# A change to a kernel

A Trainium2 kernel in raw Bass. Each change is traced through the code before it is run; then its result is given, and at the end why.

## The inputs

From the reference program:

~~~python
D_MODEL = 1024
BATCH = 1
SEQ = 1024
DEPTH = 1
CHUNK = 64
Q_BLOCK = 128
EPS = 1e-6
NEG_BIG = -1e30
EXP_CLIP = 60.0
D_MIX = D_MODEL
N_MIXERS = 4
GROUP_W = D_MIX // N_MIXERS
S5_CH = 16
S5_GROUPS = GROUP_W // S5_CH
S5_STATE = 64
S5_DT_MIN = 1e-3
S5_DT_MAX = 1e-1
HG_HEADS = 4
HG_DH = GROUP_W // HG_HEADS
FOX_HEADS = 4
FOX_DH = GROUP_W // FOX_HEADS
ML_HEADS = 4
ML_DH = GROUP_W // ML_HEADS
ML_CONV = 4
D_FF = int(math.ceil(8 * D_MODEL / 3 / 256)) * 256
COL_WIDTHS = (GROUP_W,) * 8 + (FOX_HEADS,) + (GROUP_W,) * 4 + (ML_HEADS, ML_HEADS)
D_IN = sum(COL_WIDTHS)
SPLIT_IDX = tuple(int(c) for c in np.cumsum(COL_WIDTHS)[:-1])
F32 = jnp.float32
HEAD_DIM = 64
NSA_HEADS = 8
NSA_KV_HEADS = 2
NSA_GROUP = NSA_HEADS // NSA_KV_HEADS
SWA_HEADS = 8
SWA_KV_HEADS = 2
SWA_GROUP = SWA_HEADS // SWA_KV_HEADS
NSA_WIDTH = NSA_HEADS * HEAD_DIM
SWA_WIDTH = SWA_HEADS * HEAD_DIM
NSA_KV_WIDTH = NSA_KV_HEADS * HEAD_DIM
SWA_KV_WIDTH = SWA_KV_HEADS * HEAD_DIM
def setup_inputs(seed=0):
    out = dict(first_inputs(seed))
    for name, value in second_inputs(seed + 1).items():
        if name != "x":
            out[name + "_2"] = value
    return out
def setup_inputs(seed=0):
    import zlib
    import numpy as np
    out = dict(_drawn_inputs(seed))
    spreads = {}
    factors = {'s5_lambda_re': 200.0,
     'ln_ffn_post': 2.883,
     'norm_mix_g_2': 4.737,
     'cmp_pos_k_2': 8.0,
     'cmp_pos_v_2': 3.692,
     'norm_ffn_g_2': 2.892,
     'b_group_2': 4.493,
     'b_expert_2': 5.617,
     'norm_final_g_2': 22.858,
     'sinks_2': 54.188}
    for name, (base, spread) in spreads.items():
        noise = np.random.default_rng([zlib.crc32(name.encode()), seed]).standard_normal(out[name].shape)
        drawn = base * np.exp(spread * noise) if base else spread * noise
        out[name] = jnp.asarray(drawn.astype(out[name].dtype))
    for name, factor in factors.items():
        out[name] = (out[name] * factor).astype(out[name].dtype)
    return out
~~~

## The kernel

This version passes the check below. Parts that the changes do not touch are left out, as marked.

~~~python
import numpy as np
import concourse.bass as bass
from concourse import mybir
from concourse.alu_op_type import AluOpType as ALU
F32 = mybir.dt.float32
BF16 = mybir.dt.bfloat16
ACT = mybir.ActivationFunctionType
AX = mybir.AxisListType.X
P = 128
S = 1024
D = 1024
NT = S // P
KD = D // P
GW = 256
FF = 2816
EPS = 1e-6
NEG = -1e30
TWO_PI = 6.283185307179586
ROUND = 12582912.0
IN1 = dict(s5=0, hq=256, hf=512, hi=768, hg=1024, fq=1280, fk=1536, fv=1792, ff=2048,
           mq=2052, mk=2308, mv=2564, mo=2820, mi=3076, mf=3080)
IN2 = dict(q=0, kc=512, vc=640, ks=768, vs=896, kw=1024, vw=1152, g=1280, qb=1304, kb=1816,
           vb=1944, ga=2072, gb=3096)
NC = 63
NE, EG, NG, EF = 32, 8, 4, 256
LEVELS = 7
class Lane:
    turns = True
    partner = None
    def __init__(self, sem, chained):
        self.sem, self.chained, self.count, self.steps, self.held = sem, chained, 0, [], []
    def do(self, step, after=(), chain=True):
        waits = self.held + [m for m in after if m is not None]
        self.held = []
        if self.chained and chain and self.count:
            waits.append((self.sem, self.count))
        if self.partner is not None and Lane.turns and self.partner.count:
            waits.append((self.partner.sem, self.partner.count))
        self.count += 1
        self.steps.append((waits, step, self.sem, 1))
        return (self.sem, self.count)
    def dma(self, out, in_, arrival, after=()):
        waits = self.held + [m for m in after if m is not None]
        self.held = []
        arrival.count += 16
        self.steps.append((waits, lambda e: e.dma_start(out, in_), arrival.sem, 16))
        return (arrival.sem, arrival.count)
    def emit(self, eng):
        passed = {}
        for waits, step, sem, by in self.steps:
            for s, v in waits:
                if passed.get(s.name, 0) < v:
                    eng.wait_ge(s, v)
                    passed[s.name] = v
            step(eng).then_inc(sem, by)
class Arrival:
    def __init__(self, sem):
        self.sem, self.count = sem, 0
class Region:
    def __init__(self, whole, lo, hi):
        self.whole, self.at, self.hi, self.peak = whole, lo, hi, lo
    def take(self, words, parts=P):
        lo = self.at
        self.at += words
        self.peak = max(self.peak, self.at)
        assert self.at <= self.hi, (self.at, self.hi)
        return self.whole[0:parts, lo:lo + words]
def build(nc, t, out):
    from contextlib import ExitStack
    ctx = ExitStack()
    with ctx:
        def sem(name):
            return ctx.enter_context(nc.semaphore(name))
        WORDS = 52600
        sb = ctx.enter_context(nc.sbuf_tensor("arena", [P, WORDS], F32))
        ps = ctx.enter_context(nc.psum_tensor("banks", [P, 4096], F32))
        arena = Region(sb, 0, WORDS)
        pe, act, dve, pool, sp = (Lane(sem("pe_done"), False), Lane(sem("act_done"), True),
                                  Lane(sem("dve_done"), True), Lane(sem("pool_done"), True),
                                  Lane(sem("sp_done"), False))
        lanes = [pe, act, dve, pool, sp]
        act.partner, dve.partner = dve, act
        arrivals = []
        def arrival(name):
            a = Arrival(sem(name))
            arrivals.append(a)
            return a
        def now():
            return [(l.sem, l.count) for l in lanes if l.count] + \
                   [(a.sem, a.count) for a in arrivals if a.count]
        def fence():
            marks = now()
            for l in lanes:
                l.held = list(marks)
        def tt(o, a, b, op, after=(), chain=True):
            return dve.do(lambda e: e.tensor_tensor(o, a, b, op), after, chain)
        def ts(o, a, s1, s2, op0, op1=None, after=(), chain=True):
            if op1 is None:
                return dve.do(lambda e: e.tensor_scalar(o, a, s1, None, op0), after, chain)
            return dve.do(lambda e: e.tensor_scalar(o, a, s1, s2, op0, op1), after, chain)
        def stt(o, a, s, b, op0, op1, after=(), chain=True):
            return dve.do(lambda e: e.scalar_tensor_tensor(o, a, s, b, op0, op1), after, chain)
        def scan(o, a, b, init, op0, op1, after=()):
            return dve.do(lambda e: e.tensor_tensor_scan(o, a, b, init, op0, op1), after)
        def vcopy(o, a, after=(), chain=True):
            return dve.do(lambda e: e.tensor_copy(o, a), after, chain)
        def red(o, a, op, after=(), negate=False):
            return dve.do(lambda e: e.tensor_reduce(o, a, AX, op, negate=negate), after)
        def rec(o, a, after=()):
            return dve.do(lambda e: e.reciprocal(o, a), after)
        def vset(o, v, after=()):
            return dve.do(lambda e: e.memset(o, v), after)
        def fn(o, a, f, after=(), chain=True, **k):
            return act.do(lambda e: e.activation(o, a, f, **k), after, chain)
        def acopy(o, a, after=(), chain=True):
            return act.do(lambda e: e.activation(o, a, ACT.Copy), after, chain)
        def mm(out_, pairs, after=()):
            mark = None
            for n, (l, r) in enumerate(pairs):
                first, last = n == 0, n == len(pairs) - 1
                mark = pe.do(lambda e, l=l, r=r, f=first, z=last: e.matmul(out_, l, r, start=f, stop=z),
                             after if first else ())
            return mark
        def tr(out_, in_, after=()):
            n = in_.shape[0]
            lo = in_.start_partition if isinstance(in_.start_partition, int) else in_.start_partition()
            return pe.do(lambda e: e.transpose(out_, in_, ident[lo:lo + n, lo:lo + n]), after)
        def bank(n, width=512):
            return ps[:, 512 * n:512 * n + width]
        class Banks:
            def __init__(self, banks):
                self.banks, self.n, self.free = banks, 0, {b: None for b in banks}
            def take(self):
                b = self.banks[self.n % len(self.banks)]
                self.n += 1
                return b, self.free[b]
        class Slots:
            def __init__(self, name, words, n, lane):
                self.bufs = [arena.take(words) for _ in range(n)]
                self.arr = [arrival(f"{name}{i}") for i in range(n)]
                self.n, self.free, self.lane = 0, [None] * n, lane
            def load(self, shape, sources, parts=P):
                i = self.n % len(self.bufs)
                self.n += 1
                v = shape(self.bufs[i])
                mark = None
                for pick, src in sources:
                    mark = self.lane.dma(pick(v), src, self.arr[i], [self.free[i]])
                return i, v, mark
        a_const = arrival("const_landed")
        cf = arena.take(t["c_f32"].shape[1])
        sp.dma(cf, t["c_f32"], a_const)
        ident = cf[:, 0:128]
        ones = cf[:, 128:256]
        scanmask = cf[:, 256:1280]
        at = 1280
        onehot = cf[0:4, at:at + 512].rearrange("p (h c) -> p h c", h=4)
        at += 512
        ov = cf[:, at:at + 16]
        at += 16
        iota8 = cf[:, at:at + 8]
        at += 8
        iota4 = iota8[:, 0:4]
        nb = t["c_bf16"].shape[1] // 2
        cb = arena.take(nb).bitcast(BF16)
        sp.dma(cb, t["c_bf16"], a_const)
        ident_b = cb[:, 0:128]
        causal_n = cb[:, 128:256]
        causal_t = cb[:, 256:384]
        win_mask = cb[:, 384:768]
        swa_mask = cb[:, 768:1024]
        win_l = cb[0:6, 1024:1152]
        win_r = cb[0:6, 1152:1152 + 8 * 384].rearrange("p (h c) -> p h c", h=8)
        swa_r = cb[0:6, 4224:4224 + 8 * 384].rearrange("p (h c) -> p h c", h=8)
        m8 = arena.take(512).bitcast(BF16)
        sp.dma(m8, t["c_mask"], a_const)
        level_mask = m8.bitcast(mybir.dt.uint16).rearrange("p (l c) -> p l c", l=8)
        small = {}
        for name in ("g1pre", "g2pre", "gmix", "gffn", "gmoe", "lam", "s5d", "ldt", "lbl", "convw",
                     "gate_b", "sinks", "pos_k", "pos_v"):
# ... lines 181 to 187 left out
        XW = arena.take(NT * D)
        X = XW.rearrange("p (t d) -> p t d", t=NT)
        aTW = arena.take(KD * S)
        aT = aTW.rearrange("p (k s) -> p k s", k=KD)
        stat = arena.take(1024)
        base = arena.at
        def rstd_of(dst, src, n, after=()):
            ts(dst, src, 1.0 / n, EPS, ALU.mult, ALU.add, after)
            fn(dst, dst, ACT.Ln, [(dve.sem, dve.count)])
            return fn(dst, dst, ACT.Exp, scale=-0.5)
        def norm_to_T(gain, ready, scratch):
            ring = Banks([0, 1, 2, 3])
            ss, rs = stat[:, 0:NT], stat[:, NT:2 * NT]
            for i in range(NT):
                m = act.do(lambda e, i=i: e.activation(scratch[:, 0:D], X[:, i, :], ACT.Square,
                                                       accum_out=ss[:, i:i + 1]), [ready[i]])
            r = rstd_of(rs, ss, D, [m])
            for i in range(NT):
                xs = scratch[:, D * (1 + i % 2):D * (2 + i % 2)]
                m = ts(xs, X[:, i, :], rs[:, i:i + 1], None, ALU.mult,
                       after=[r, norm_to_T.read[i % 2]])
                for half in range(2):
                    b, freed = ring.take()
                    for q in range(4):
                        k = 4 * half + q
                        mt = tr(bank(b)[:, P * q:P * q + P], xs[:, P * k:P * k + P], [m, freed])
                    g = gain[:, 4 * half:4 * half + 4].unsqueeze(2).broadcast_to([P, 4, P])
                    ring.free[b] = tt(aT[:, 4 * half:4 * half + 4, P * i:P * i + P],
                                      bank(b).rearrange("p (q c) -> p q c", q=4), g, ALU.mult, [mt])
                norm_to_T.read[i % 2] = mt
            norm_to_T.read = [None, None]
            return ring.free[b]
        norm_to_T.read = [None, None]
        a_x = [arrival(f"x{i}_landed") for i in range(NT)]
        xin = t["x"].rearrange("(t p) d -> t p d", p=P)
        ready = [sp.dma(X[:, i, :], xin[i], a_x[i]) for i in range(NT)]
        sp.held = []
        scratch = arena.take(3 * D)
        a_ready = norm_to_T(small["g1pre"], ready, scratch)
        fence()
        arena.at = base
# ... lines 229 to 233 left out
        def evac(o, i, after):
            turn[0] += 1
            return acopy(o, i, after) if turn[0] % 2 else vcopy(o, i, after)
        def w_load(w, cols):
            src = w.rearrange("(k p) c -> p k c", p=P)
            picks, at_ = [], 0
            for c, n in cols:
                picks.append((lambda v, a=at_, n=n: v[:, :, a:a + n], src[:, :, c:c + n]))
                at_ += n
            return wslots.load(lambda b: b[:, 0:KD * at_].rearrange("p (k c) -> p k c", k=KD), picks)
        def proj_T(w, cols, dsts):
            slot, wv, landed = w_load(w, cols)
            for m, dst in enumerate(dsts):
                for n in range(2):
                    b, freed = proj_banks.take()
                    mk = mm(bank(b), [(wv[:, k, P * m:P * m + P], aT[:, k, 512 * n:512 * n + 512])
                                      for k in range(KD)], [landed, freed])
                    proj_banks.free[b] = e = evac(dst[:, 512 * n:512 * n + 512], bank(b), [mk])
            wslots.free[slot] = mk
            return e
        def proj_N(w, cols, put):
            width = sum(n for _, n in cols)
            slot, wv, landed = w_load(w, cols)
            for i in range(NT):
                b, freed = proj_banks.take()
                mk = mm(bank(b, width), [(aT[:, k, P * i:P * i + P], wv[:, k, :]) for k in range(KD)],
                        [landed, freed])
                proj_banks.free[b] = e = evac(put(i, bank(b, width))[0], put(i, bank(b, width))[1], [mk])
            wslots.free[slot] = mk
            return e
        def v2(w, a="a"):
            return w.rearrange("p (a s) -> p a s", a=2)
        def sigmoid_(o, i, tmp=None):
            fn(o, i, ACT.Exp, now(), scale=-1.0)
            ts(o, o, 1.0, None, ALU.add, after=[(act.sem, act.count)])
            return rec(o, o)
# ... lines 270 to 435 left out
        arena.at = base_w
# ... lines 437 to 442 left out
        Z = [arena.take(2 * S), hz]
# ... lines 444 to 453 left out
        fn(hE, hE, ACT.Exp, [(dve.sem, dve.count)], scale=-1.0)
# ... lines 455 to 489 left out
        before = now()
# ... lines 491 to 526 left out
        for level in range(LEVELS + 1):
            if level < LEVELS:
                H = 1 << level
# ... lines 530 to 575 left out
        arena.at = base_w
# ... lines 577 to 579 left out
        rows = arena.take(7 * S, 4)
        fF, wI, mM, lF, tR, sR, zR = (rows[:, S * n:S * n + S] for n in range(7))
        gb = small["gate_b"]
        def gate_rows(dst, c0, bias):
            for n in range(2):
                b, freed = proj_banks.take()
                for q in range(4):
                    mt = tr(bank(b)[0:4, P * q:P * q + P], g3[:, 4 * n + q, c0:c0 + 4], [freed] + now())
                proj_banks.free[b] = ts(dst[:, 512 * n:512 * n + 512], bank(b)[0:4], bias, None,
                                        ALU.add, after=[mt])
        def log_sigmoid_rows(dst, src):
            stt(sR, src, -1.0, src, ALU.mult, ALU.max, now())
            fn(sR, sR, ACT.Exp, [(dve.sem, dve.count)], scale=-1.0)
            m = fn(sR, sR, ACT.Ln, bias=1.0)
            return stt(dst, src, 0.0, sR, ALU.min, ALU.subtract, [m])
# ... lines 595 to 612 left out
        before = now()
        for src, o in ((wI, wN), (sR, eN)):
# ... lines 615 to 619 left out
        class Attention:
            def __init__(self):
                self.Pm = [arena.take(S) for _ in range(2)]
                self.PT = [arena.take(S) for _ in range(2)]
                self.mneg, self.z = arena.take(64), arena.take(64)
                self.s_free, self.p_free, self.pt_free = [None] * 2, [None] * 2, [None] * 2
                self.t_ring = Banks([4, 5])
                self.n = 0
            def run(self, units, finish, ready):
                Lane.turns = False
                self.run_(units, finish, ready)
                Lane.turns = True
            def run_(self, units, finish, ready):
                pending = None
                o_free = [None, None]
                for u_ in list(units) + [None]:
                    cur = None
                    if u_ is not None:
                        cur = self.scores(u_, ready)
                    if pending is not None:
                        self.values(pending, o_free, finish)
                    pending = cur
            def scores(self, u_, ready):
                p = self.n % 2
                slot = self.n % 64
# ... lines 645 to 716 left out
        def fox_unit(i, h):
            r0, f = 64 * (h % 2), h // 2
            w = P * (i + 1)
            def bias(c0, c1):
                got = [(c0, c1, onehot[:, h, :], fF[:, c0:c1])]
                if c1 == w:
                    got.append((w - P, w, ident_b, causal_n))
                return got
            return dict(q=fq3[r0:r0 + 64, f, P * i:P * i + P],
                        k=lambda c0, c1: fk3[r0:r0 + 64, f, c0:c1], width=w, bias=bias,
                        v=lambda n: fv3[:, n, 64 * h:64 * h + 64], tile=i, head=h, heads=4,
                        last=h == 3)
        def fox_finish(i, o, rz, after):
            return tt(of3[:, i, :].rearrange("p (h c) -> p h c", h=4),
                      o.rearrange("p (h c) -> p h c", h=4), rz.unsqueeze(2).broadcast_to([P, 4, 64]),
                      ALU.mult, after)
# ... lines 733 to 736 left out
        arena.at = base_g
# ... lines 738 to 747 left out
        for n, (src, dst) in enumerate(((mq, cq), (mk_, ck))):
# ... lines 749 to 764 left out
        before = now()
# ... lines 766 to 776 left out
        pending = None
# ... lines 778 to 825 left out
        arena.at = base_w
# ... lines 827 to 840 left out
        def proj_out_N(w, srcT, kt, dst, tag):
            for c in range(4):
                slot, wv, landed = wslots.load(
                    lambda b: b[:, 0:kt * 256].rearrange("p (k c) -> p k c", k=kt),
                    [(lambda v: v, w.rearrange("(k p) c -> p k c", p=P)[:, :, 256 * c:256 * c + 256])])
                for i in range(NT):
                    b, freed = proj_banks.take()
                    mk = mm(bank(b, 256), [(srcT[:, k, P * i:P * i + P], wv[:, k, :]) for k in range(kt)],
                            [landed, freed])
                    proj_banks.free[b] = e = evac(dst[:, i, 256 * c:256 * c + 256], bank(b, 256), [mk])
                wslots.free[slot] = mk
            return e
# ... lines 853 to 855 left out
        ready = [sp.dma(X[:, i, :], xin[i], a_x[i]) for i in range(NT)]
# ... lines 857 to 860 left out
        arena.at = base_w
        scratch = arena.take(3 * D)
        norm_to_T(small["g2pre"], [None] * NT, scratch)
        fence()
        arena.at = base_w
        NF = FF // P
        hT = arena.take(NF * S).rearrange("p (f s) -> p f s", f=NF)
        tmp4 = [arena.take(512) for _ in range(4)]
        fb = Banks([0, 1, 2, 3, 4, 5, 6, 7])
        tfree = [None] * 4
        def swiglu(gate_b, up_b, o, after, k):
            tp = tmp4[k % 4]
            m = fn(tp, bank(gate_b), ACT.Exp, after + [tfree[k % 4]], scale=-1.0)
            ts(tp, tp, 1.0, None, ALU.add, after=[m])
            rec(tp, tp)
            tt(tp, tp, bank(gate_b), ALU.mult)
            m = tt(o, tp, bank(up_b), ALU.mult)
            tfree[k % 4] = m
            fb.free[gate_b] = fb.free[up_b] = m
            return m
        kcount = [0]
        Lane.turns = False
# ... lines 883 to 917 left out
        arena.at = base_w
        Lane.turns = True
        post_norm_residual(F1, t["g2post"], "ffn")
        fence()
        arena.at = base_w
        scratch = arena.take(3 * D)
        norm_to_T(small["gffn"], [None] * NT, scratch)
        fence()
        arena.at = base_w
        w2 = t["w_in_2"]
        OA = arena.take(NT * 512).rearrange("p (t c) -> p t c", t=NT)
# ... lines 929 to 931 left out
        BL = arena.take(S // 2).bitcast(BF16)
# ... lines 933 to 935 left out
        def heads_proj(c, dst):
            for i in range(0, 4, 2):
                proj_T(w2, [(c + 64 * h, 64) for h in (i, i + 4, i + 1, i + 5)],
                       [dst[:, i], dst[:, i + 1]])
# ... lines 940 to 954 left out
        AB = [arena.take(S) for _ in range(2)]
# ... lines 956 to 958 left out
        for n, (wn, pos) in enumerate((("cmp_w1_k", "pos_k"), ("cmp_w1_v", "pos_v"))):
# ... lines 960 to 1002 left out
        arena.at = base_c
# ... lines 1004 to 1061 left out
        arena.at = base_2
# ... lines 1063 to 1068 left out
        BR = arena.take(8 * S // 2).bitcast(BF16)
# ... lines 1070 to 1075 left out
        def unit_2(i, h, q, kT, V, vcol, w, k_lo, bias, sink=None):
            g = h // 4
            r0 = 64 * g
            return dict(q=q[r0:r0 + 64, h % 4, P * i:P * i + P],
                        k=lambda c0, c1: kT[r0:r0 + 64, k_lo + c0:k_lo + c1], width=w, bias=bias,
                        v=lambda n: V[:, k_lo // P + n, vcol + 64 * g:vcol + 64 * g + 64],
                        tile=i, head=h, heads=8, last=h == 7, sink=sink)
        def gated_finish(branch):
            def finish(i, o, rz, after):
                tt(coef.unsqueeze(2), rz.unsqueeze(2), g24[:, i, :, branch:branch + 1], ALU.mult)
                m = tt(prod.rearrange("p (h c) -> p h c", h=8), o.rearrange("p (h c) -> p h c", h=8),
                       coef.unsqueeze(2).broadcast_to([P, 8, 64]), ALU.mult, after)
                tt(OA[:, i, :], OA[:, i, :], prod, ALU.add)
                return m
            return finish
        def slc_unit(i, h):
            w = P * (i + 1)
            def bias(c0, c1):
                got = [(c0, c1, BL[:, P * i:P * i + P], BR3[:, h, c0:c1])]
                if c1 == w:
                    got.append((w - P, w, ident_b, causal_n))
                return got
            return unit_2(i, h, qa, kx2[:, 0], vx3, 0, w, 0, bias)
        def band_unit(i, h, q, kT, V, vcol, nprev, mask, rows_r, sink=None):
            nb1 = min(i, nprev) + 1
            skip = P * (nprev + 1 - nb1)
            rs = P * (2 - nprev) + skip
            def bias(c0, c1):
                return [(c0, c1, win_l, rows_r[:, h, rs + c0:rs + c1]),
                        (c0, c1, ident_b, mask[:, skip + c0:skip + c1])]
            return unit_2(i, h, q, kT, V, vcol, P * nb1, P * (i + 1 - nb1), bias, sink)
# ... lines 1107 to 1110 left out
        arena.at = base_2
        OB = arena.take(NT * 512).rearrange("p (t c) -> p t c", t=NT)
# ... lines 1113 to 1121 left out
        def swa_finish(i, o, rz, after):
            return tt(OB[:, i, :].rearrange("p (h c) -> p h c", h=8),
                      o.rearrange("p (h c) -> p h c", h=8), rz.unsqueeze(2).broadcast_to([P, 8, 64]),
                      ALU.mult, after)
# ... lines 1126 to 1128 left out
        arena.at = base_o
        OAT = arena.take(4 * S).rearrange("p (k s) -> p k s", k=4)
        OBT = arena.take(4 * S).rearrange("p (k s) -> p k s", k=4)
        for src, dst in ((OA, OAT), (OB, OBT)):
# ... lines 1133 to 1140 left out
        arena.at = base_w
        mixT = arena.take(8 * S).rearrange("p (k s) -> p k s", k=8)
        arena.at = keep_at
# ... lines 1144 to 1146 left out
        arena.at = base_2
        tmp4 = [arena.take(512) for _ in range(4)]
        arena.at = keep_at
        tfree = [None] * 4
# ... lines 1151 to 1182 left out
        for c in range(4):
            slot, wv, landed = w_load(t["w_o"], [(256 * c, 256)])
            for i in range(NT):
                b, freed = proj_banks.take()
                mk = mm(bank(b, 256), [(mixT[:, k, P * i:P * i + P], wv[:, k, :]) for k in range(KD)],
                        [landed, freed])
                xs = X[:, i, 256 * c:256 * c + 256]
                proj_banks.free[b] = tt(xs, xs, bank(b, 256), ALU.add, [mk])
            wslots.free[slot] = mk
        fence()
        arena.at = base_w
        scratch = arena.take(3 * D)
        norm_to_T(small["gmoe"], [None] * NT, scratch)
        fence()
        arena.at = base_w
        lg = arena.take(NT * 36)
        lg3 = lg.rearrange("p (t c) -> p t c", t=NT)
        bias36 = arena.take(36)
        a_b36 = arrival("router_bias_landed")
        b36 = sp.dma(bias36, t["b_router"].partition_broadcast(P), a_b36)
        proj_N(t["w_router"], [(0, 36)], lambda i, b: (lg3[:, i, :], b))
        tt(lg3, lg3, bias36.unsqueeze(1).broadcast_to([P, NT, 36]), ALU.add, now())
        rt = arena.take(1024)
        gm = rt[:, 0:8]
        oh = rt[:, 32:64].rearrange("p (t c) -> p t c", t=NT)
        eq = rt[:, 64:128]
        ein = rt[:, 128:192].rearrange("p (t c) -> p t c", t=NT)
        m1 = rt[:, 192:256].rearrange("p (t c) -> p t c", t=NT)
        m2 = rt[:, 256:320].rearrange("p (t c) -> p t c", t=NT)
        v1, v2_, pg, p1, p2, ix = (rt[:, 320 + 8 * n:328 + 8 * n] for n in range(6))
        we = rt[:, 384:448].rearrange("p (t c) -> p t c", t=NT)
        tm = rt[:, 448:512].rearrange("p (t c) -> p t c", t=NT)
        W32 = arena.take(256).rearrange("p (t g e) -> p t g e", t=NT, g=NG)
        bc3 = lambda a, n: a.unsqueeze(2).broadcast_to([P, NT, n])
        def first_max(vals, n, value, hot, io):
            red(value, vals, ALU.max)
            tt(hot, vals, bc3(value, n), ALU.is_equal)
            ts(hot, hot, -64.0, 64.0, ALU.mult, ALU.add)
            tt(hot, hot, io.unsqueeze(1).broadcast_to([P, NT, n]), ALU.add)
            red(ix, hot, ALU.min)
            return tt(hot, hot, bc3(ix, n), ALU.is_equal)
# ... lines 1224 to 1240 left out
        first_max(tm, 8, v2_, m2, iota8)
        tt(p2, v2_, v1, ALU.subtract)
        m = fn(p2, p2, ACT.Exp, [(dve.sem, dve.count)])
        ts(p1, p2, 1.0, None, ALU.add, after=[m])
        rec(p1, p1)
        tt(p1, p1, pg, ALU.mult)
        tt(p2, p2, p1, ALU.mult)
        tt(m1, m1, bc3(p1, 8), ALU.mult)
        tt(m2, m2, bc3(p2, 8), ALU.mult)
        tt(we, m1, m2, ALU.add)
        for g in range(NG):
            tt(W32[:, :, g, :], we, oh[:, :, g:g + 1].broadcast_to([P, NT, EG]), ALU.mult)
        W32f = W32.rearrange("p t g e -> p t (g e)")
        fence()
        eslots = Slots("expert_landed", 6144, 2, sp)
        eh = [arena.take(2 * S).rearrange("p (m s) -> p m s", m=2) for _ in range(2)]
        tmp4 = [arena.take(512) for _ in range(4)]
        tfree = [None] * 4
        fb = Banks([0, 1, 2, 3])
        db = Banks([4, 5, 6, 7])
        eh_free = [None, None]
        k9 = 0
        def expert_up(e):
            nonlocal k9
            wge = t["w_ge"][e].rearrange("(k p) c -> p k c", p=P)
            wue = t["w_ue"][e].rearrange("(k p) c -> p k c", p=P)
            wde = t["w_de"][e].rearrange("(k p) c -> p k c", p=P)
            slot, wv, landed = eslots.load(lambda b: b, [
                (lambda v: v[:, 0:2048].rearrange("p (k c) -> p k c", k=KD), wge),
                (lambda v: v[:, 2048:4096].rearrange("p (k c) -> p k c", k=KD), wue),
                (lambda v: v[:, 4096:6144].rearrange("p (k c) -> p k c", k=2), wde)])
            wg = wv[:, 0:2048].rearrange("p (k c) -> p k c", k=KD)
            wu = wv[:, 2048:4096].rearrange("p (k c) -> p k c", k=KD)
            for mt_ in range(2):
                for n in range(2):
                    cols = slice(512 * n, 512 * n + 512)
                    bg, f1 = fb.take()
                    mm(bank(bg), [(wg[:, k, P * mt_:P * mt_ + P], aT[:, k, cols]) for k in range(KD)],
                       [landed, f1])
                    bu, f2 = fb.take()
                    mk = mm(bank(bu), [(wu[:, k, P * mt_:P * mt_ + P], aT[:, k, cols])
                                       for k in range(KD)], [f2])
                    m = swiglu2(bg, bu, eh[e % 2][:, mt_, cols], [mk, eh_free[e % 2]])
            return slot, wv, m
        def swiglu2(bg, bu, o, after):
            nonlocal k9
            tp = tmp4[k9 % 4]
            m = fn(tp, bank(bg), ACT.Exp, after + [tfree[k9 % 4]], scale=-1.0)
            ts(tp, tp, 1.0, None, ALU.add, after=[m])
            rec(tp, tp)
            tt(tp, tp, bank(bg), ALU.mult)
            m = tt(o, tp, bank(bu), ALU.mult, after)
            tfree[k9 % 4] = m
            fb.free[bg] = fb.free[bu] = m
            k9 += 1
            return m
        def expert_down(e, slot, wv, ready_):
            wd_ = wv[:, 4096:6144].rearrange("p (k c) -> p k c", k=2)
            for i in range(NT):
                for n in range(2):
                    b, freed = db.take()
                    mk = mm(bank(b), [(eh[e % 2][:, k, P * i:P * i + P], wd_[:, k, 512 * n:512 * n + 512])
                                      for k in range(2)], [ready_, freed])
                    xs = X[:, i, 512 * n:512 * n + 512]
                    db.free[b] = stt(xs, bank(b), W32f[:, i, e:e + 1], xs, ALU.mult, ALU.add, [mk])
            eslots.free[slot] = mk
            eh_free[e % 2] = mk
        pending = None
        Lane.turns = False
        for e in range(NE + 1):
            cur = (e, *expert_up(e)) if e < NE else None
            if pending is not None:
                expert_down(*pending)
            pending = cur
        fence()
        arena.at = base_w
        Lane.turns = True
        gfin = arena.take(D)
        a_gf = arrival("final_gain_landed")
        gl = sp.dma(gfin, t["g_final"].partition_broadcast(P), a_gf)
        sq = arena.take(D)
        ss = stat[:, 0:8]
# ... lines 1323 to 1333 left out
        def _(eng):
            sp.emit(eng)
            eng.wait_ge(*stored)
        @block.tensor
        def _(eng):
            pe.emit(eng)
        @block.vector
        def _(eng):
            dve.emit(eng)
        @block.scalar
        def _(eng):
            act.emit(eng)
        if pool.steps:
            @block.gpsimd
            def _(eng):
                pool.emit(eng)
def shape_constants():
    bf = np.dtype("bfloat16")
    f32 = np.float32
    r = np.arange(P)
    c = np.zeros((P, 1280 + 512 + 16 + 8), f32)
    c[:, 0:128] = np.eye(P)
    c[:, 128:256] = 1.0
    c[:, 256:1280] = (np.arange(S) % P != 0)[None, :]
    for h in range(4):
        c[h, 1280 + 128 * h:1280 + 128 * h + 128] = 1.0
# ... lines 1360 to 1368 left out
    def parts(a):
        a = np.asarray(a, np.float64)
        got = []
        for _ in range(3):
            q = a.astype(bf)
            got.append(q)
            a = a - q.astype(np.float64)
        return got
    b = np.zeros((P, 4224 + 8 * 384), bf)
    b[:, 0:128] = np.eye(P)
    b[:, 128:256] = np.where(r[None, :] > r[:, None], NEG, 0)
    b[:, 256:384] = np.where(r[:, None] > r[None, :], NEG, 0)
    kw = np.arange(384) - 256
    dist = r[:, None] - kw[None, :]
    b[:, 384:768] = np.where((dist >= 0) & (dist < 256), 0, NEG)
# ... lines 1384 to 1387 left out
    for lo, sl in ((1152, nsa), (4224, swa)):
# ... lines 1389 to 1418 left out
    cur = tok[:, None] // 64
# ... lines 1420 to 1422 left out
    add = np.where(forced, 1e9, np.where(valid, 0, NEG)).astype(f32)
# ... lines 1424 to 1426 left out
def kernel(**inputs):
# ... lines 1428 to 1431 left out
    def cols(v):
        return np.ascontiguousarray(v.reshape(-1, P).T)
    def states(v):
        return v.reshape(8, P).T
    def blocks(v):
        o = np.zeros((P, 8, 32), f32)
        w = v.reshape(8, 2, 64, 16)
        for g in range(2):
            o[64 * g:64 * g + 64, :, 16 * g:16 * g + 16] = w[:, g].transpose(1, 0, 2)
        return o.reshape(P, 256)
# ... lines 1442 to 1472 left out
    for name, v in x.items():
        v = np.ascontiguousarray(v)
        arrays["in_" + name] = v
        handles[name] = nc.dram_tensor("in_" + name, v.shape, mybir.dt.from_np(v.dtype),
                                       kind="ExternalInput").ap()
    out = nc.dram_tensor("out", (S, D), F32, kind="ExternalOutput").ap()
# ... lines 1479 to 1482 left out
~~~

## The check

Each version is built for the chip and then run in the instruction-level simulator with its race detector on. The run must end, and the outputs must be finite and agree with the reference within bounds. A version can fail by a data race, a semaphore race, a deadlock, NaN or inf, wrong values, a read of memory that it has not written, or a refusal by the build. The simulator fills memory that was never written with NaN and refuses most reads of bytes that still belong to an earlier tile.

## Change 1, to the kernel above

~~~diff
--- before.py
+++ after.py
@@ -23,6 +23,8 @@
            vb=1944, ga=2072, gb=3096)
 NC = 63
 NE, EG, NG, EF = 32, 8, 4, 256
+NOV = (2 * S - 1) // P
+NBLK = NE + NOV
 LEVELS = 7
 class Lane:
     turns = True
@@ -112,6 +114,19 @@
             return dve.do(lambda e: e.memset(o, v), after)
         def fn(o, a, f, after=(), chain=True, **k):
             return act.do(lambda e: e.activation(o, a, f, **k), after, chain)
+        def indirect(o, o_rows, i, i_rows, arrival_, after):
+            wrap = lambda r: None if r is None else bass.IndirectOffsetOnAxis(ap=r, axis=0)
+            pool_steps = [m for m in after if m is not None]
+            arrival_.count += 16
+            if i_rows is None:
+                step = lambda e: e.indirect_dma_start(out=o, out_offset=wrap(o_rows), in_=i,
+                                                      in_offset=None)
+            else:
+                step = lambda e: e.indirect_dma_start(out=o, out_offset=None, in_=i,
+                                                      in_offset=wrap(i_rows))
+            pool.steps.append((pool.held + pool_steps, step, arrival_.sem, 16))
+            pool.held = []
+            return (arrival_.sem, arrival_.count)
         def acopy(o, a, after=(), chain=True):
             return act.do(lambda e: e.activation(o, a, ACT.Copy), after, chain)
         def mm(out_, pairs, after=()):
@@ -147,6 +162,10 @@
                 for pick, src in sources:
                     mark = self.lane.dma(pick(v), src, self.arr[i], [self.free[i]])
                 return i, v, mark
+        hn = nc.dram_tensor("norm_rows", (S, D), F32, kind="Internal").ap()
+        slot_map = nc.dram_tensor("slot_map", (NBLK * P, 1), F32, kind="Internal").ap()
+        yb = nc.dram_tensor("expert_rows", (NBLK * P, D), F32, kind="Internal").ap()
+        a_rows = [arrival(f"norm_rows{n}_written") for n in range(2)]
         a_const = arrival("const_landed")
         cf = arena.take(t["c_f32"].shape[1])
         sp.dma(cf, t["c_f32"], a_const)
@@ -161,6 +180,10 @@
         iota8 = cf[:, at:at + 8]
         at += 8
         iota4 = iota8[:, 0:4]
+        iota16 = cf[:, at:at + 16]
+        steps128 = cf[:, at + 16:at + 16 + NOV]
+        e128 = cf[:, at + 32:at + 64]
+        tokid = cf[:, at + 64:at + 72]
         nb = t["c_bf16"].shape[1] // 2
         cb = arena.take(nb).bitcast(BF16)
         sp.dma(cb, t["c_bf16"], a_const)
@@ -169,6 +192,8 @@
         causal_t = cb[:, 256:384]
         win_mask = cb[:, 384:768]
         swa_mask = cb[:, 768:1024]
+        ones_b = cb[:, 7296:7424]
+        before_b = cb[:, 7424:7552]
         win_l = cb[0:6, 1024:1152]
         win_r = cb[0:6, 1152:1152 + 8 * 384].rearrange("p (h c) -> p h c", h=8)
         swa_r = cb[0:6, 4224:4224 + 8 * 384].rearrange("p (h c) -> p h c", h=8)
@@ -195,7 +220,7 @@
             ts(dst, src, 1.0 / n, EPS, ALU.mult, ALU.add, after)
             fn(dst, dst, ACT.Ln, [(dve.sem, dve.count)])
             return fn(dst, dst, ACT.Exp, scale=-0.5)
-        def norm_to_T(gain, ready, scratch):
+        def norm_to_T(gain, ready, scratch, rows_out=None):
             ring = Banks([0, 1, 2, 3])
             ss, rs = stat[:, 0:NT], stat[:, NT:2 * NT]
             for i in range(NT):
@@ -205,7 +230,7 @@
             for i in range(NT):
                 xs = scratch[:, D * (1 + i % 2):D * (2 + i % 2)]
                 m = ts(xs, X[:, i, :], rs[:, i:i + 1], None, ALU.mult,
-                       after=[r, norm_to_T.read[i % 2]])
+                       after=[r, norm_to_T.read[i % 2], norm_to_T.also[i % 2]])
                 for half in range(2):
                     b, freed = ring.take()
                     for q in range(4):
@@ -214,10 +239,15 @@
                     g = gain[:, 4 * half:4 * half + 4].unsqueeze(2).broadcast_to([P, 4, P])
                     ring.free[b] = tt(aT[:, 4 * half:4 * half + 4, P * i:P * i + P],
                                       bank(b).rearrange("p (q c) -> p q c", q=4), g, ALU.mult, [mt])
+                if rows_out is not None:
+                    w_ = sp.dma(rows_out[P * i:P * i + P, :], xs, a_rows[i % 2], [m])
                 norm_to_T.read[i % 2] = mt
+                if rows_out is not None:
+                    norm_to_T.also[i % 2] = w_
             norm_to_T.read = [None, None]
             return ring.free[b]
         norm_to_T.read = [None, None]
+        norm_to_T.also = [None, None]
         a_x = [arrival(f"x{i}_landed") for i in range(NT)]
         xin = t["x"].rearrange("(t p) d -> t p d", p=P)
         ready = [sp.dma(X[:, i, :], xin[i], a_x[i]) for i in range(NT)]
@@ -1192,9 +1222,10 @@
         fence()
         arena.at = base_w
         scratch = arena.take(3 * D)
-        norm_to_T(small["gmoe"], [None] * NT, scratch)
+        norm_to_T(small["gmoe"], [None] * NT, scratch, hn)
         fence()
         arena.at = base_w
+        eslots = Slots("expert_landed", 6144, 3, sp)
         lg = arena.take(NT * 36)
         lg3 = lg.rearrange("p (t c) -> p t c", t=NT)
         bias36 = arena.take(36)
@@ -1212,7 +1243,6 @@
         v1, v2_, pg, p1, p2, ix = (rt[:, 320 + 8 * n:328 + 8 * n] for n in range(6))
         we = rt[:, 384:448].rearrange("p (t c) -> p t c", t=NT)
         tm = rt[:, 448:512].rearrange("p (t c) -> p t c", t=NT)
-        W32 = arena.take(256).rearrange("p (t g e) -> p t g e", t=NT, g=NG)
         bc3 = lambda a, n: a.unsqueeze(2).broadcast_to([P, NT, n])
         def first_max(vals, n, value, hot, io):
             red(value, vals, ALU.max)
@@ -1245,76 +1275,180 @@
         rec(p1, p1)
         tt(p1, p1, pg, ALU.mult)
         tt(p2, p2, p1, ALU.mult)
-        tt(m1, m1, bc3(p1, 8), ALU.mult)
-        tt(m2, m2, bc3(p2, 8), ALU.mult)
-        tt(we, m1, m2, ALU.add)
+        one1 = rt[:, 512:768].rearrange("p (t g e) -> p t g e", t=NT, g=NG)
+        one2 = rt[:, 768:1024].rearrange("p (t g e) -> p t g e", t=NT, g=NG)
         for g in range(NG):
-            tt(W32[:, :, g, :], we, oh[:, :, g:g + 1].broadcast_to([P, NT, EG]), ALU.mult)
-        W32f = W32.rearrange("p t g e -> p t (g e)")
-        fence()
-        eslots = Slots("expert_landed", 6144, 2, sp)
-        eh = [arena.take(2 * S).rearrange("p (m s) -> p m s", m=2) for _ in range(2)]
-        tmp4 = [arena.take(512) for _ in range(4)]
-        tfree = [None] * 4
-        fb = Banks([0, 1, 2, 3])
-        db = Banks([4, 5, 6, 7])
-        eh_free = [None, None]
-        k9 = 0
-        def expert_up(e):
-            nonlocal k9
-            wge = t["w_ge"][e].rearrange("(k p) c -> p k c", p=P)
-            wue = t["w_ue"][e].rearrange("(k p) c -> p k c", p=P)
-            wde = t["w_de"][e].rearrange("(k p) c -> p k c", p=P)
-            slot, wv, landed = eslots.load(lambda b: b, [
-                (lambda v: v[:, 0:2048].rearrange("p (k c) -> p k c", k=KD), wge),
-                (lambda v: v[:, 2048:4096].rearrange("p (k c) -> p k c", k=KD), wue),
-                (lambda v: v[:, 4096:6144].rearrange("p (k c) -> p k c", k=2), wde)])
+            sel = oh[:, :, g:g + 1].broadcast_to([P, NT, EG])
+            tt(one1[:, :, g, :], m1, sel, ALU.mult)
+            tt(one2[:, :, g, :], m2, sel, ALU.mult)
+        o1 = one1.rearrange("p t g e -> p t (g e)")
+        o2 = one2.rearrange("p t g e -> p t (g e)")
+        chosen = arena.take(128).bitcast(BF16).rearrange("p (t e) -> p t e", t=NT)
+        m = tt(chosen, o1, o2, ALU.add)
+        before = now()
+        for i in range(NT):
+            pairs = [(ones_b, chosen[:, j, :]) for j in range(i)] + [(before_b, chosen[:, i, :])]
+            mk = mm(bank(0)[:, NE * i:NE * i + NE], pairs, before)
+        mk = mm(bank(1, NE), [(ones_b, chosen[:, j, :]) for j in range(NT)], before)
+        posw = arena.take(2 * 256)
+        pos = posw[:, 0:256].rearrange("p (t e) -> p t e", t=NT)
+        far = posw[:, 256:512].rearrange("p (t e) -> p t e", t=NT)
+        ew = arena.take(5 * NE)
+        cnt, more, upto, shift, one_row = (ew[:, NE * n:NE * n + NE] for n in range(5))
+        grid = arena.take(NE * NOV)
+        vcopy(posw[:, 0:256], bank(0, 256), [mk])
+        vcopy(cnt, bank(1, NE))
+        g1 = grid.rearrange("p (e b) -> p e b", e=NE)
+        tt(g1, cnt.unsqueeze(2).broadcast_to([P, NE, NOV]),
+           steps128.unsqueeze(1).broadcast_to([P, NE, NOV]), ALU.is_gt)
+        red(more, g1, ALU.add)
+        vset(one_row, 1.0)
+        scan(upto, one_row, more, 0.0, ALU.mult, ALU.add)
+        g2 = grid.rearrange("p (b e) -> p b e", b=NOV)
+        ov_e = arena.take(NOV)
+        tt(g2, upto.unsqueeze(1).broadcast_to([P, NOV, NE]),
+           iota16[:, 0:NOV].unsqueeze(2).broadcast_to([P, NOV, NE]), ALU.is_le)
+        red(ov_e, g2, ALU.add)
+        ts(ov_e, ov_e, float(NE - 1), None, ALU.min)
+        ov_i = arena.take(NOV).bitcast(mybir.dt.int32)
+        m_ov = vcopy(ov_i, ov_e)
+        tt(shift, upto, more, ALU.subtract)
+        ts(shift, shift, 128.0, 128.0 * (NE - 1), ALU.mult, ALU.add)
+        tt(shift, shift, e128, ALU.subtract)
+        rows3 = lambda a: a.unsqueeze(1).broadcast_to([P, NT, NE])
+        ts(far, pos, 128.0, None, ALU.is_ge)
+        tt(far, far, rows3(shift), ALU.mult)
+        tt(pos, pos, far, ALU.add)
+        tt(pos, pos, rows3(e128), ALU.add)
+        dstf = arena.take(16)
+        tt(far, pos, o1, ALU.mult)
+        red(dstf[:, 0:8], far, ALU.add)
+        tt(far, pos, o2, ALU.mult)
+        red(dstf[:, 8:16], far, ALU.add)
+        dsti = arena.take(16).bitcast(mybir.dt.uint32)
+        m_dst = vcopy(dsti, dstf)
+        zslot = grid[0:NBLK, 0:P]
+        m = vset(zslot, 0.0)
+        a_map = arrival("slot_map_cleared")
+        cleared = sp.dma(slot_map.rearrange("(b s) o -> b (s o)", s=P), zslot, a_map, [m])
+        a_sc = arrival("tokens_scattered")
+        for k in range(2):
+            for i in range(NT):
+                scattered = indirect(slot_map, dsti[:, 8 * k + i:8 * k + i + 1], tokid[:, i:i + 1],
+                                     None, a_sc, [cleared, m_dst])
+        smap = arena.take(P)
+        a_sm = arrival("slot_map_loaded")
+        got = sp.dma(smap[0:NBLK, :], slot_map.rearrange("(b s) o -> b (s o)", s=P), a_sm, [scattered])
+        mt = tr(bank(2)[:, 0:NBLK], smap[0:NBLK, :], [got] + now())
+        idx = arena.take(NBLK).bitcast(mybir.dt.uint32)
+        m_idx = vcopy(idx, bank(2, NBLK), [mt])
+        fence()
+        Lane.turns = False
+        xg = [aTW[:, D * n:D * n + D] for n in range(3)]
+        xgT = [aTW[:, D * (3 + n):D * (4 + n)].rearrange("p (k s) -> p k s", k=KD) for n in range(2)]
+        yo = [aTW[:, D * (5 + n):D * (6 + n)] for n in range(3)]
+        a_xg = [arrival(f"rows{n}_gathered") for n in range(3)]
+        a_yo = [arrival(f"rows{n}_written") for n in range(3)]
+        hid_ = [arena.take(256) for _ in range(2)]
+        sg = [arena.take(256) for _ in range(2)]
+        xg_free, xgT_free, yo_free, hid_free, sg_free = ([None] * 3, [None] * 2, [None] * 3,
+                                                         [None] * 2, [None] * 2)
+        tb_, ub_, db_ = Banks([0, 1]), Banks([2, 3]), Banks([4, 5, 6, 7])
+        def expert_weights(b_):
+            if b_ < NE:
+                i = eslots.n % len(eslots.bufs)
+                pick = lambda e: slice(b_, b_ + 1)
+                after = [eslots.free[i]]
+            else:
+                pick = None
+            def shape(b):
+                return b
+            if b_ < NE:
+                srcs = [(t["w_ge"][b_], 0, KD), (t["w_ue"][b_], 2048, KD), (t["w_de"][b_], 4096, 2)]
+                return eslots.load(shape, [
+                    (lambda v, lo=lo, k=k: v[:, lo:lo + 2048].rearrange("p (k c) -> p k c", k=k),
+                     w.rearrange("(k p) c -> p k c", p=P)) for w, lo, k in srcs])
+            i = eslots.n % len(eslots.bufs)
+            eslots.n += 1
+            v = eslots.bufs[i]
+            arr = eslots.arr[i]
+            number = {}
+            for n, (w, lo, k) in enumerate(((t["w_ge"], 0, KD), (t["w_ue"], 2048, KD),
+                                            (t["w_de"], 4096, 2))):
+                arr.count += 16
+                def step(e, n=n, w=w, lo=lo, k=k):
+                    if n == 0:
+                        number["e"] = e.value_load(ov_i[0:1, b_ - NE:b_ - NE + 1], min_val=0,
+                                                   max_val=NE - 1)
+                    src = w[bass.ds(number["e"], 1)].rearrange("o (k p) c -> p (o k) c", p=P)
+                    return e.dma_start(v[:, lo:lo + 2048].rearrange("p (k c) -> p k c", k=k), src)
+                sp.steps.append(([m for m in (eslots.free[i], m_ov) if m is not None], step,
+                                 arr.sem, 16))
+            return i, v, (arr.sem, arr.count)
+        def block_up(b_):
+            n3, n2 = b_ % 3, b_ % 2
+            slot, wv, landed = expert_weights(b_)
+            rows = indirect(xg[n3], None, hn, idx[:, b_:b_ + 1], a_xg[n3], [m_idx, xg_free[n3]])
+            for half in range(2):
+                b, freed = tb_.take()
+                for q in range(4):
+                    k = 4 * half + q
+                    mt = tr(bank(b)[:, P * q:P * q + P], xg[n3][:, P * k:P * k + P], [rows, freed])
+                g = small["gmoe"][:, 4 * half:4 * half + 4].unsqueeze(2).broadcast_to([P, 4, P])
+                tb_.free[b] = e_ = tt(xgT[n2][:, 4 * half:4 * half + 4, :],
+                                      bank(b).rearrange("p (q c) -> p q c", q=4), g, ALU.mult,
+                                      [mt, xgT_free[n2]])
+            xg_free[n3] = mt
             wg = wv[:, 0:2048].rearrange("p (k c) -> p k c", k=KD)
             wu = wv[:, 2048:4096].rearrange("p (k c) -> p k c", k=KD)
-            for mt_ in range(2):
-                for n in range(2):
-                    cols = slice(512 * n, 512 * n + 512)
-                    bg, f1 = fb.take()
-                    mm(bank(bg), [(wg[:, k, P * mt_:P * mt_ + P], aT[:, k, cols]) for k in range(KD)],
-                       [landed, f1])
-                    bu, f2 = fb.take()
-                    mk = mm(bank(bu), [(wu[:, k, P * mt_:P * mt_ + P], aT[:, k, cols])
-                                       for k in range(KD)], [f2])
-                    m = swiglu2(bg, bu, eh[e % 2][:, mt_, cols], [mk, eh_free[e % 2]])
-            return slot, wv, m
-        def swiglu2(bg, bu, o, after):
-            nonlocal k9
-            tp = tmp4[k9 % 4]
-            m = fn(tp, bank(bg), ACT.Exp, after + [tfree[k9 % 4]], scale=-1.0)
+            b, freed = ub_.take()
+            for n, w in enumerate((wg, wu)):
+                for mt_ in range(2):
+                    mk = mm(bank(b)[:, 256 * n + P * mt_:256 * n + P * mt_ + P],
+                            [(w[:, k, P * mt_:P * mt_ + P], xgT[n2][:, k, :]) for k in range(KD)],
+                            [e_, landed, freed])
+            xgT_free[n2] = mk
+            tp = sg[n2]
+            m = fn(tp, bank(b, 256), ACT.Exp, [mk, sg_free[n2]], scale=-1.0)
             ts(tp, tp, 1.0, None, ALU.add, after=[m])
             rec(tp, tp)
-            tt(tp, tp, bank(bg), ALU.mult)
-            m = tt(o, tp, bank(bu), ALU.mult, after)
-            tfree[k9 % 4] = m
-            fb.free[bg] = fb.free[bu] = m
-            k9 += 1
-            return m
-        def expert_down(e, slot, wv, ready_):
+            tt(tp, tp, bank(b, 256), ALU.mult)
+            m = tt(hid_[n2], tp, bank(b)[:, 256:512], ALU.mult, [hid_free[n2]])
+            sg_free[n2] = ub_.free[b] = m
+            return b_, slot, wv, m
+        def block_down(b_, slot, wv, ready_):
+            n3, n2 = b_ % 3, b_ % 2
             wd_ = wv[:, 4096:6144].rearrange("p (k c) -> p k c", k=2)
-            for i in range(NT):
-                for n in range(2):
-                    b, freed = db.take()
-                    mk = mm(bank(b), [(eh[e % 2][:, k, P * i:P * i + P], wd_[:, k, 512 * n:512 * n + 512])
-                                      for k in range(2)], [ready_, freed])
-                    xs = X[:, i, 512 * n:512 * n + 512]
-                    db.free[b] = stt(xs, bank(b), W32f[:, i, e:e + 1], xs, ALU.mult, ALU.add, [mk])
+            ev = []
+            for n in range(2):
+                b, freed = db_.take()
+                mk = mm(bank(b), [(hid_[n2][:, P * k:P * k + P], wd_[:, k, 512 * n:512 * n + 512])
+                                  for k in range(2)], [ready_, freed])
+                db_.free[b] = acopy(yo[n3][:, 512 * n:512 * n + 512], bank(b), [mk, yo_free[n3]])
+                ev.append(db_.free[b])
             eslots.free[slot] = mk
-            eh_free[e % 2] = mk
+            hid_free[n2] = mk
+            yo_free[n3] = act.dma(yb[P * b_:P * b_ + P, :], yo[n3], a_yo[n3], ev)
         pending = None
-        Lane.turns = False
-        for e in range(NE + 1):
-            cur = (e, *expert_up(e)) if e < NE else None
+        for b_ in range(NBLK + 1):
+            cur = block_up(b_) if b_ < NBLK else None
             if pending is not None:
-                expert_down(*pending)
+                block_down(*pending)
             pending = cur
+        yg = [aTW[:, D * n:D * n + D] for n in range(4)]
+        a_yg = [arrival(f"results{n}_gathered") for n in range(4)]
+        yg_free = [None] * 4
+        pw = [p1, p2]
+        allw = [(a.sem, a.count) for a in a_yo] + [(pe.sem, pe.count), (dve.sem, dve.count)]
+        for i in range(NT):
+            for k in range(2):
+                n = (2 * i + k) % 4
+                rows = indirect(yg[n], None, yb, dsti[:, 8 * k + i:8 * k + i + 1], a_yg[n],
+                                allw + [yg_free[n]])
+                yg_free[n] = stt(X[:, i, :], yg[n], pw[k][:, i:i + 1], X[:, i, :], ALU.mult, ALU.add,
+                                 [rows])
         fence()
         arena.at = base_w
-        Lane.turns = True
         gfin = arena.take(D)
         a_gf = arrival("final_gain_landed")
         gl = sp.dma(gfin, t["g_final"].partition_broadcast(P), a_gf)
@@ -1351,7 +1485,11 @@
     bf = np.dtype("bfloat16")
     f32 = np.float32
     r = np.arange(P)
-    c = np.zeros((P, 1280 + 512 + 16 + 8), f32)
+    c = np.zeros((P, 1280 + 512 + 16 + 8 + 72), f32)
+    c[:, 1816:1832] = np.arange(16)[None, :]
+    c[:, 1832:1832 + NOV] = 128.0 * np.arange(1, NOV + 1)[None, :]
+    c[:, 1848:1880] = 128.0 * np.arange(32)[None, :]
+    c[:, 1880:1888] = r[:, None] + 128 * np.arange(8)[None, :]
     c[:, 0:128] = np.eye(P)
     c[:, 128:256] = 1.0
     c[:, 256:1280] = (np.arange(S) % P != 0)[None, :]
@@ -1374,7 +1512,9 @@
             got.append(q)
             a = a - q.astype(np.float64)
         return got
-    b = np.zeros((P, 4224 + 8 * 384), bf)
+    b = np.zeros((P, 4224 + 8 * 384 + 256), bf)
+    b[:, 7296:7424] = 1.0
+    b[:, 7424:7552] = r[:, None] < r[None, :]
     b[:, 0:128] = np.eye(P)
     b[:, 128:256] = np.where(r[None, :] > r[:, None], NEG, 0)
     b[:, 256:384] = np.where(r[:, None] > r[None, :], NEG, 0)
~~~

### Trace

**Step 1. The hunks in order.**
- `NOV = 2047 // 128 = 15` and `NBLK = 47`.
- `indirect` appends Pool DMA steps that add 16 to an arrival.
- New DRAM tensors: `hn` [1024,1024], `slot_map` [6016,1], `yb` [6016,1024]. New pair `a_rows`.
- `cf` grows by 72 words and `cb` by 256 bf16. New views: `iota16`, `steps128`, `e128`, `tokid`, `ones_b`, `before_b`.
- `norm_to_T` can store its scaled rows, guarded by `norm_to_T.also`.
- `eslots` has three buffers and is taken earlier. `W32` goes.
- Dense experts give way to routing arithmetic (banks 0, 1, 2), a scatter, 47 expert blocks (banks 0-7, all of `aTW`) and a result gather.
- `Lane.turns = True` before the final norm goes.

**Step 2. Constants.** `at` after `iota8` is 1280+512+16+8 = 1816. The views are 1816:1832, 1832:1847, 1848:1880 and 1880:1888. The host writes exactly those columns, in a width of 1888. For bf16, 4224+3072 = 7296, so `ones_b` is 7296:7424 and `before_b` 7424:7552, both filled. `r[:, None] < r[None, :]` puts 1 where k < m, an exclusive prefix once used as lhsT.

**Step 3. Row store.** Tile 0: `ts` writes `xs`, and `sp.dma(..., a_rows[0], [m])` waits for it. Tile 2 rewrites that half only after `norm_to_T.also[0]`, value 16. The next DMA on that semaphore waits on tile 2's `ts`, so its increments cannot mix with tile 0's. Tile 7 leaves both counts at 64. `fence()` records both, so Pool's first step holds until `hn` has landed.

**Step 4. Space.** The new phase takes 18432 words for `eslots` and 3889 for the rest: 288, 36, 1024, 128, 512, 160, 480, 15, 15, 16, 16, 128, 47, 512, 512. That is 22321 words, below the 22528+2048 = 24576 of the FFN phase from the same `base_w`. The 200 words of constants raise every phase. The sizes of `small` and `wslots` are left out, so the total cannot be formed.

**Step 5. Counting matmuls.** Could eight start groups in bank 0 destroy each other? Group i writes columns 32i..32i+31 and finishes before group i+1 starts. The Trainium skill's PSUM page says a starting matmul clears bits over the bank, not data. Since no group is left open, the sums stay. `before = now()` orders the bf16 `chosen` write and the older bank users. `vcopy(posw[:, 0:256], bank(0, 256), [mk])` waits for the last PE step, bank 1 included.

**Step 6. Slot arithmetic.** With count 300, `is_gt` holds for 128 and 256, so `more` = 2. The scan computes 1*state+more, an inclusive sum. Overflow block b belongs to the number of experts with `upto <= b`, clamped to 31. For position 130, the shift is 128*excl + 128*31 - 128e, and adding `e128` gives 128*31 + 128*excl + 130 = 128*(32+excl) + 2. That is the right block and row. Position 5 gives 128e+5. Can overflow exceed 15 blocks? There are 2048 assignments and each overflow block needs more than a full 128 before it, so at most 15 arise. All values are exact in fp32, and `vcopy` makes uint32.

**Step 7. Map.** `zslot` is [47,128] inside a 480-word `grid`, whose last reader is an earlier DVE reduction. `cleared` waits for the memset; each scatter waits `[cleared, m_dst]`. Sixteen scatters share `a_sc`, but the only wait is for the full 256. Their destinations are distinct slots, because each token's two experts differ and positions within an expert are unique. `got` waits 256 before SP reads the map. The transpose takes 47 input partitions with `ident[0:47, 0:47]` and gives [128,47] in bank 2. Unused slots hold 0, a valid row, so no gather goes out of range.

**Step 8. Weights.** Block 0 loads slot 0 to 48. Block 3 reuses slot 0 after `eslots.free[0]`, the last down matmul of block 0, recorded in the trip that ran `block_up(1)`. PE had waited for 48 before. Block 32 takes slot 2, `value_load` runs after `m_ov`, and three DMAs add 48. `number`, `v`, `arr` and `b_` belong to that call, so late emission reads the right ones. The first step (n = 0) fills `number["e"]` before n = 1, 2 use it. The rearranges give [128,8,256] twice and [128,2,1024]. Block 46 uses column 14, inside 15. SP's held marks went to block 0's first load, and its in-order waits cover the rest.

**Step 9. Up side.** `xg`, `xgT`, `yo` fill `aTW` at 0-2, 3-4, 5-7 without overlap. Gather b+3 waits `xg_free`, the last transpose of b, which follows `rows`. `xgT` is rewritten after b-2's up matmuls. Banks 0 and 1 return after their DVE read. Bank 2 or 3 gets four successive groups of 128 columns, and `freed` is b-2's final DVE multiply. ACT reads the gate after `mk`; DVE reads that bank after ACT's mark, so with turns off these two still do not meet there. `sg_free` and `hid_free` guard the buffers; each DVE multiply has one PSUM input.

**Step 10. Down side.** Does the ACT queue deadlock on its own DMA? Trip b issues exp(b), two copies for b-1, then the DMA. The copy for block 3 waits DMA 0, issued three blocks earlier, so it is met. The DMA waits `ev`, ACT's own completions of both halves. Each `a_yo` wait precedes the next DMA on that semaphore. PE writes banks 4-7 only after the matching copy. The 48th trip drains block 46, so every row of `yb` is written.

**Step 11. Combination.** `yg` covers `aTW` 0-3, over `xg` and `xgT[0]`. `allw` waits all three `a_yo`, PE and DVE totals, which closes both the `yb` read and the overwrites. Gather 4 reuses `yg[0]` after the `stt` that read it. `p1` and `p2` sit at rt 344:360, clear of `one1` and `one2` at 512:1024. The scalar is [P,1] and all SBUF inputs start at partition 0.

**Step 12. Turns left off.** Does the final norm depend on alternation between ACT and DVE? `rstd_of` names its marks: `after` on `ts`, `(dve.sem, dve.count)` on Ln, ACT chaining on Exp, and it returns a mark. `fence()` holds all lanes at entry. The remaining final lines are left out; a missing mark there would now be a data race. The printed helper shows none, and no PSUM use is printed for this part.

**Step 13. Weighing.** No certain fault was found. The riskiest new access is the `yb` gather into `aTW`, closed by `allw`. The remaining risks, in the order they would be met, are arena space, the builder's view of `value_load` and indirect DMAs, and the unseen final norm without turns. The forecast is a pass.

Verdict before the run: it passes the check (chance of passing: 77 in 100).

### Result

The version passed the check.

## Why change 1 passed

A near version failed with a semaphore race:

~~~text
SemaphoreRace: DVE (I-18487) waits for semaphore $105 norm_rows_written >= 16, which can be met by SP (I-394) (incremented it to 16) and also by SP (I-396) (incremented it to 32): on hardware the wait may pass after either.
~~~

From that version to this one:

~~~diff
--- before.py
+++ after.py
@@ -166,5 +166,5 @@
         slot_map = nc.dram_tensor("slot_map", (NBLK * P, 1), F32, kind="Internal").ap()
         yb = nc.dram_tensor("expert_rows", (NBLK * P, D), F32, kind="Internal").ap()
-        a_rows = arrival("norm_rows_written")
+        a_rows = [arrival(f"norm_rows{n}_written") for n in range(2)]
         a_const = arrival("const_landed")
         cf = arena.take(t["c_f32"].shape[1])
@@ -241,5 +241,5 @@
                                       bank(b).rearrange("p (q c) -> p q c", q=4), g, ALU.mult, [mt])
                 if rows_out is not None:
-                    w_ = sp.dma(rows_out[P * i:P * i + P, :], xs, a_rows, [m])
+                    w_ = sp.dma(rows_out[P * i:P * i + P, :], xs, a_rows[i % 2], [m])
                 norm_to_T.read[i % 2] = mt
                 if rows_out is not None:
~~~

The near version broke in the new row store in `norm_to_T`. Each tile's `xs` half is stored to `hn` by SP while the next tile is scaled into the other half. Tile 2 overwrites tile 0's half, so its `ts` waits on `norm_to_T.also[i % 2]`, value 16.

With one `a_rows`, tiles 0 and 1 both add 16 to it, and nothing orders tile 1's increment after tile 2's wait or after tile 0's increment. The message says the DVE wait for `norm_rows_written >= 16` can be met by I-394 or I-396. Likely these are the stores of tiles 0 and 1, and I-18487 is tile 2's `ts`.

The fix is `a_rows[i % 2]`. Tile 2's store is the next one on semaphore 0, and it waits through `[m]` on the `ts` that already waited for 16. At most one store per semaphore is in flight, through tile 7, where both stand at 64.

The deciding rule is in the message, and the Trainium skill's DMA page gives the cause: engines finish independently, so each in-flight slot needs its own semaphore. The same shape holds for `a_xg`, `a_yo` and `a_yg`. Each `eslots` arrival takes three DMAs per load, but its wait is for all three and the next load on it waits for the buffer to be freed. The sixteen scatters may share `a_sc`, because the wait is only for the full 256.

On a chip. No chip run of this version is shown, and a pass in the simulator leaves that open.

The trace in hindsight. The forecast was right. Step 3 decided it: it followed one half and one semaphore from tile 0 to tile 2 and showed that the next increment depends on the wait. The space sum 22321 against 24576, slot 128*(32+excl)+2, and counts 48, 64 and 256 all recount. Step 7's "each token's two experts differ" rests on left-out routing lines, and step 12 on the left-out final norm. The pass settles, for the simulator, the arena total, acceptance of `value_load` and the indirect DMAs, and the norm without turns. Step 13 ranks the `yb` gather as riskiest; the near run shows the row store was at least as exposed.

To carry over. When a change adds DMAs out of a double-buffered tile, check each wait below the semaphore's final count: every increment of that semaphore beyond those that the value counts must be ordered after the wait or after the increments that the value counts. One semaphore per buffer half does this if the next DMA on it depends on that wait.
